# A change to a kernel

A Trainium2 kernel in Tile for eight cores. Each change is traced through the code before it is run; then its result is given, and at the end why.

## The inputs

From the reference program:

~~~python
D_MODEL = 1024
BATCH = 1
SEQ = 1024
DEPTH = 2
MIX_WIDTH = D_MODEL
ATT_WIDTH = MIX_WIDTH // 2
FOURIER_WIDTH = MIX_WIDTH - ATT_WIDTH
N_HEADS = 8
HEAD_DIM = ATT_WIDTH // (2 * N_HEADS)
V_HEAD_DIM = 2 * HEAD_DIM
N_FGROUPS = 4
FGROUP_DIM = FOURIER_WIDTH // N_FGROUPS
IN_COLS = 3 * ATT_WIDTH + FOURIER_WIDTH
D_FF = ((8 * D_MODEL + 3 * 256 - 1) // (3 * 256)) * 256
Q_BLOCK = 128
LN_EPS = 1e-5
SUBLN_EPS = 1e-5
ALPHA = (2.0 * DEPTH) ** 0.25
BETA = (8.0 * DEPTH) ** -0.25
LAMBDA_STD = 0.1
kernel_name = 'hymba_diffattn_fnet_deepnorm_encoder'
_drawn_inputs = setup_float32
def setup_float32(seed: int = 0) -> dict:
    key = jax.random.key(0)
    ks = jax.random.split(key, 16)
    f32 = jnp.float32
    nrm = lambda k, shape: jax.random.normal(k, shape, f32)
    return {
        'x': nrm(ks[0], (BATCH, SEQ, D_MODEL)),
        'ln_in_g': 1.0 + 0.01 * nrm(ks[1], (D_MODEL,)),
        'ln_in_b': 0.01 * nrm(ks[2], (D_MODEL,)),
        'w_in': nrm(ks[3], (DEPTH, D_MODEL, IN_COLS)) * D_MODEL ** -0.5,
        'lam_params': LAMBDA_STD * nrm(ks[4], (DEPTH, 4, HEAD_DIM)),
        'subln_g': 1.0 + 0.01 * nrm(ks[5], (DEPTH, V_HEAD_DIM)),
        'w_f': nrm(ks[6], (DEPTH, N_FGROUPS, FGROUP_DIM, FGROUP_DIM)) * FGROUP_DIM ** -0.5,
        'b_f': 0.01 * nrm(ks[7], (DEPTH, FOURIER_WIDTH)),
        'w_o': nrm(ks[8], (DEPTH, MIX_WIDTH, D_MODEL)) * (MIX_WIDTH ** -0.5 * BETA),
        'ln1_g': 1.0 + 0.01 * nrm(ks[9], (DEPTH, D_MODEL)),
        'ln1_b': 0.01 * nrm(ks[10], (DEPTH, D_MODEL)),
        'w_gu': nrm(ks[11], (DEPTH, D_MODEL, 2 * D_FF)) * D_MODEL ** -0.5,
        'w_down': nrm(ks[12], (DEPTH, D_FF, D_MODEL)) * (D_FF ** -0.5 * BETA),
        'ln2_g': 1.0 + 0.01 * nrm(ks[13], (DEPTH, D_MODEL)),
        'ln2_b': 0.01 * nrm(ks[14], (DEPTH, D_MODEL)),
    }
def setup_float32(seed=0):
    import zlib
    import numpy as np
    out = dict(_drawn_inputs(seed))
    spreads = {}
    factors = {'ln_in_g': 4.741,
     'ln_in_b': 2.824,
     'lam_params': 4.736,
     'subln_g': 35.763,
     'b_f': 33.919,
     'ln1_g': 3.685,
     'ln1_b': 3.479,
     'ln2_g': 3.815,
     'ln2_b': 3.603}
    for name, (base, spread) in spreads.items():
        noise = np.random.default_rng([zlib.crc32(name.encode()), seed]).standard_normal(out[name].shape)
        drawn = base * np.exp(spread * noise) if base else spread * noise
        out[name] = __import__('jax').numpy.asarray(drawn.astype(out[name].dtype))
    for name, factor in factors.items():
        out[name] = (out[name] * factor).astype(out[name].dtype)
    return out
def setup_inputs():
    return {k: jnp.asarray(v).astype(jnp.bfloat16) for k, v in setup_float32(0).items()}
~~~

## The kernel

This version passes the check below.

~~~python
import math
import numpy as np
import concourse.bass as bass
from concourse import mybir
BF = mybir.dt.bfloat16
H = mybir.dt.float16
F = mybir.dt.float32
FR = mybir.dt.float32r
AF = mybir.ActivationFunctionType
OP = mybir.AluOpType
AX = mybir.AxisListType
GROUPS = [list(range(8))]
ALPHA = (2.0 * 2) ** 0.25
EPS = 1e-5
NB = 12
def input_shard_spec():
    eight = ("core_a", "core_b", "hbm")
    return {
        "x": (None, eight, None),
        "w_f": (None, ("core_a", "core_b"), None, "hbm"),
        "b_f": (None, eight),
    }
def _tables():
    n = np.arange(1024)
    tt = np.arange(512).reshape(256, 2).T.reshape(512)
    ang = 2 * np.pi * ((np.outer(n[:512], tt)) % 1024) / 1024
    cs = np.stack([np.cos(ang) / 32, np.sin(ang) / 32])
    cs = cs.reshape(2, 4, 128, 512).transpose(2, 0, 1, 3).reshape(128, 2 * 4 * 512)
    m = np.arange(128)
    ang = 2 * np.pi * ((np.outer(m, m)) % 128) / 128
    cc = np.stack([np.cos(ang), np.sin(ang)]).transpose(1, 0, 2).reshape(128, 256) / math.sqrt(128)
    alt = np.where(n % 2 == 0, 1.0, -1.0).reshape(8, 128).T / 32
    ident = np.eye(128)
    small = np.concatenate([cc, ident, alt], 1).astype(np.float16)
    slopes = 2.0 ** -np.arange(1, 9)
    aug = np.zeros((8, 3, 3, 1024), np.float32)
    for c in range(8):
        s = slopes[c]
        aug[c, 1:, 0] = 1
        aug[c, 0, 1] = s * n
        aug[c, 0, 2] = 1
        aug[c, 1, 1] = -1
        aug[c, 1, 2] = s * n
        aug[c, 2, 1] = 1
        aug[c, 2, 2] = -s * n
    d = -2.0 * np.maximum(m[None, :] - m[:, None], 0)
    diag = np.stack([s * d for s in slopes]).astype(np.float16)
    return cs.astype(np.float16), small, aug, diag, ident.astype(np.float32)
def kernel(tc, ins, outs):
    nc = tc.nc
    V, S, G, T = nc.vector, nc.scalar, nc.gpsimd, nc.tensor
    cs_np, small_np, aug_np, diag_np, ident_np = _tables()
    cs_d = nc.inline_tensor(cs_np, name="cs_tab")
    small_d = nc.inline_tensor(small_np, name="small_tab")
    aug_d = nc.inline_tensor(aug_np, name="aug_tab")
    diag_d = nc.inline_tensor(diag_np, name="diag_tab")
    ident_d = nc.inline_tensor(ident_np, name="ident_tab")
    pid = nc.scalar.partition_id()
    from contextlib import ExitStack, contextmanager
    with ExitStack() as es:
        cp = es.enter_context(tc.sbuf_pool(name="const", bufs=1))
        wp = es.enter_context(tc.sbuf_pool(name="wring", bufs=NB))
        ap = es.enter_context(tc.sbuf_pool(name="acts", bufs=1))
        tp = es.enter_context(tc.sbuf_pool(name="tmp", bufs=3))
        pp = es.enter_context(tc.psum_pool(name="psc", bufs=1))
        cur = [None]
        def bank(pool, tag, bufs, dt=F, cols=512):
            return pool.tile([128, cols], dt, tag=tag, bufs=bufs, name="ps" + tag)
        def bA():
            return bank(cur[0], "A", 3)
        def bB():
            return bank(cur[0], "B", 3)
        def bS():
            return bank(cur[0], "S", 3, F, 1024)
        def bC():
            return bank(pp, "C", 2)
        def bCh():
            return bank(pp, "C", 2, H, 1024)
        def phase(name):
            @contextmanager
            def f():
                with tc.psum_pool(name=name, bufs=1) as p:
                    cur[0] = p
                    yield
                cur[0] = None
            return f()
        pieces = {}
        gate = [None]
        def gated(d):
            if gate[0] is not None:
                tc.add_manual_dep(d.ins, gate[0].ins.name, mybir.DependencyInfo(mybir.DependencyClass.Sync, mybir.DependencyReason.DATA), reason="gate")
            return d
        def dma(out, in_):
            return gated(nc.sync.dma_start(out=out, in_=in_))
        def wtile(key):
            t = wp.tile([128, 4096], BF, tag="w", name="w")
            pieces[key] = t
            return t
        def load_in(l, half, q):
            w = ins["w_in"][l].rearrange("(k p) n -> p k n", p=128)
            c0 = 1024 if half == "vu" else 0
            t = wtile((l, half, q))
            dma(out=t[:].rearrange("p (k n) -> p k n", k=4), in_=w[:, 4 * q:4 * q + 4, c0:c0 + 1024])
        def load_o(l):
            wa = ins["w_o"][l, 0:512].rearrange("(r p) n -> p r n", p=64)
            wf = ins["w_o"][l, 512:1024].rearrange("(r p) n -> p r n", p=64)
            for q in range(2):
                t = wtile((l, "o", q))
                tv = t[:].rearrange("p (k n) -> p k n", k=4)
                dma(out=tv[0:64], in_=wa[:, 4 * q:4 * q + 4, :])
                dma(out=tv[64:128], in_=wf[:, 4 * q:4 * q + 4, :])
        def load_ffn(l, k0, k1):
            seq = []
            wg = ins["w_gu"][l].rearrange("(k p) n -> p k n", p=128)
            wd = ins["w_down"][l].rearrange("(k p) n -> p k n", p=128)
            def gu(j):
                t = wtile((l, "gu", j))
                tv = t[:].rearrange("p (k n) -> p k n", k=8)
                dma(out=tv[:, :, 0:256], in_=wg[:, :, 256 * j:256 * j + 256])
                dma(out=tv[:, :, 256:512], in_=wg[:, :, 2816 + 256 * j:2816 + 256 * j + 256])
            def dn(i):
                t = wtile((l, "dn", i))
                n = min(4, 22 - 4 * i)
                dma(out=t[:, 0:n * 1024].rearrange("p (k n) -> p k n", k=n), in_=wd[:, 4 * i:4 * i + n, :])
            for i in range(6):
                seq += [(gu, j) for j in (2 * i, 2 * i + 1) if j < 11] + [(dn, i)]
            for f, i in seq[k0:k1]:
                f(i)
        bc = {}
        bcsrc = {"in_g": ins["ln_in_g"][:], "in_b": ins["ln_in_b"][:]}
        for l in range(2):
            for n in ("ln1_g", "ln1_b", "ln2_g", "ln2_b"):
                bcsrc[f"{n}{l}"] = ins[n][l]
        def load_bc(*keys):
            for key in keys:
                t = ap.tile([128, 1024], BF, tag="bc", bufs=4, name="bc")
                dma(out=t[:], in_=bcsrc[key].unsqueeze(0).to_broadcast([128, 1024]))
                bc[key] = t
        xt = cp.tile([128, 1024], BF, name="xt")
        nc.sync.dma_start(out=xt[:], in_=ins["x"][0])
        gbrow = []
        for key, eng in (("in_g", nc.scalar), ("in_b", nc.sync)):
            t = ap.tile([128, 1024], BF, tag="bc", bufs=4, name="bc")
            eng.dma_start(out=t[0:1, :], in_=bcsrc[key].unsqueeze(0))
            gbrow.append(t)
        identR = cp.tile([128, 128], FR, name="identR")
        ident32 = identR[:].bitcast(F)
        nc.scalar.dma_start(out=ident32, in_=ident_d[:, :])
        ones = cp.tile([1, 128], BF, name="ones")
        V.memset(ones[:], 1.0)
        load_in(0, "qk", 0)
        QK3 = cp.tile([128, 3, 1024], FR, name="QK3")
        Q, KL, KR = QK3[:, 0, :], QK3[:, 1, :], QK3[:, 2, :]
        for eng, b, k in ((G, 32, slice(0, 3)), (V, 96, slice(0, 2)), (G, 96, slice(2, 3))):
            eng.memset(QK3[b:b + 32, k].bitcast(F), 0.0)
        for b in (32, 96):
            nc.scalar.dma_start(out=QK3[b:b + 3].bitcast(F), in_=aug_d[bass.ds(pid, 1)].rearrange("o i r n -> (o r) i n"))
        load_in(0, "qk", 1)
        D = cp.tile([128, 128], H, name="D")
        nc.scalar.dma_start(out=D[:], in_=diag_d[bass.ds(pid, 1)].rearrange("o r n -> (o r) n"))
        load_in(0, "vu", 0)
        load_in(0, "vu", 1)
        small = cp.tile([128, 392], H, name="small")
        nc.sync.dma_start(out=small[:], in_=small_d[:, :])
        lamt = cp.tile([128, 256], BF, name="lamt")
        nc.sync.dma_start(out=lamt[:], in_=ins["lam_params"].rearrange("l a d -> (l a d)").unsqueeze(0).to_broadcast([128, 256]))
        wf_sb = cp.tile([128, 2, 64], BF, name="wf_sb")
        nc.sync.dma_start(out=wf_sb[:], in_=ins["w_f"].rearrange("l o c d -> c (l o) d"))
        prow = cp.tile([32, 128], BF, name="prow")
        G.memset(prow[:], 0.0)
        nc.sync.dma_start(out=prow[0:2, 0:64], in_=ins["subln_g"][:, :])
        nc.sync.dma_start(out=prow[0:2, 64:128], in_=ins["b_f"][:, :])
        nc.sync.dma_start(out=prow[2:4, 0:64], in_=ins["b_f"][:, :])
        CS = cp.tile([128, 2, 4, 512], H, name="CS")
        ident16 = small[:, 256:384]
        cch = small[:, 0:256].rearrange("p (a c) -> p a c", a=2)
        alt = small[:, 384:392]
        nhalf = cp.tile([128, 8], F, name="nhalf")
        G.memset(nhalf[:], -0.5)
        aident = cp.tile([128, 128], F, name="aident")
        G.tensor_scalar(out=aident[:], in0=ident32, scalar1=ALPHA, scalar2=None, op0=OP.mult)
        v1 = cp.tile([128, 8, 66], H, name="v1")
        G.memset(v1[:, :, 64:66], 1.0)
        v_sb = v1[:, :, 0:64]
        nmpad = []
        for i in range(2):
            t = cp.tile([128, 128], BF, name=f"nmpad{i}")
            G.memset(t[:], 0.0)
            nmpad.append(t)
        u_sb = cp.tile([128, 8, 128], H, name="u_sb")
        mixR = cp.tile([128, 8, 128], H, name="mixR")
        qsc = cp.tile([128, 1], F, name="qsc")
        V.memset(qsc[0:64, :], 32.0 ** -0.5)
        V.memset(qsc[64:128, :], 1.0)
        HALF = (slice(0, 512), slice(512, 1024))
        def halves(key):
            return [bc[key][:, h] for h in HALF]
        def warm(ps, n, lhsT, rhs):
            for _ in range(n):
                T.matmul(ps, lhsT=lhsT, rhs=rhs, start=True, stop=True)
        def ln_begin(zp, g):
            st = tp.tile([128, 3, 6], F, name="st")
            for i, (c, n, z) in enumerate(zp):
                V.bn_stats(out=st[:, i, :], in_=z)
            mv = tp.tile([128, 2], F, name="mv")
            V.bn_aggr(out=mv[:], in_=st[:, 0:len(zp), :])
            ve = tp.tile([128, 1], F, name="ve")
            V.tensor_scalar(out=ve[:], in0=mv[:, 1:2], scalar1=EPS, scalar2=None, op0=OP.add)
            rs = tp.tile([128, 1], F, name="rs")
            G.tensor_tensor(out=rs[:], in0=ve[:], in1=nhalf[:, 0:1], op=OP.pow)
            A = ap.tile([128, 1024], F, name="A")
            def centre(i):
                for c, n, z in zp:
                    if c // 512 == i:
                        V.scalar_tensor_tensor(out=A[:, c:c + n], in0=z, scalar=mv[:, 0:1], in1=g[i][:, c - 512 * i:c - 512 * i + n], op0=OP.subtract, op1=OP.mult)
            return A, rs, centre
        def ln_end(out, ln, b, i, first=True):
            A, rs, centre = ln
            if first:
                centre(i)
            V.scalar_tensor_tensor(out=out[:, HALF[i]], in0=A[:, HALF[i]], scalar=rs[:], in1=b[i], op0=OP.mult, op1=OP.add)
        def to_inproj(zh, g, b):
            ln = ln_begin(zh, g)
            hres = ap.tile([128, 1024], F, tag="hres", bufs=2, name="hres")
            hi = ap.tile([128, 8, 128], H, name="hi")
            lo = ap.tile([128, 8, 128], H, name="lo")
            pss = []
            with tc.manual_schedule(engines={mybir.EngineType.DVE}):
                for i in range(2):
                    ln_end(hres, ln, b, i)
                    ps = bC()
                    pss.append(ps)
                    for k in range(4):
                        kt = 4 * i + k
                        T.transpose(ps[:, 128 * k:128 * k + 128], hres[:, 128 * kt:128 * kt + 128], ident32)
                    S.activation(hi[:, 4 * i:4 * i + 4, :].rearrange("p k r -> p (k r)"), ps[:], AF.Copy)
            for i in range(2):
                V.tensor_tensor(
                    out=lo[:, 4 * i:4 * i + 4, :].rearrange("p k r -> p (k r)"),
                    in0=pss[i][:],
                    in1=hi[:, 4 * i:4 * i + 4, :].rearrange("p k r -> p (k r)"),
                    op=OP.subtract,
                )
            return hi, lo, hres
        def inproj(l, hi, lo, mid):
            qk = ap.tile([128, 8, 128], FR, name="qk")
            banks = [bS(), bS()]
            for half in range(2):
                w = pieces[(l, "qk", half)][:].rearrange("p (k n) -> p k n", k=4)
                for x, src in enumerate((hi, lo)):
                    for s in range(8):
                        p = banks[s // 4]
                        o = 128 * (s % 4)
                        for k in range(4):
                            for side in range(2):
                                T.matmul(
                                    p[64 * side:64 * side + 64, o:o + 128],
                                    lhsT=w[:, k, 512 * side + 64 * s:512 * side + 64 * s + 64],
                                    rhs=src[:, 4 * half + k, :],
                                    start=(half == 0 and x == 0 and s % 4 == 0 and k == 0),
                                    stop=(half == 1 and x == 1 and s % 4 == 3 and k == 3),
                                    skip_group_check=True,
                                )
            S.activation(qk[:, 0:4, :].rearrange("p s r -> p (s r)"), banks[0][:, 0:512], AF.Copy, scale=qsc[:])
            V.tensor_scalar(out=qk[:, 4:8, :].rearrange("p s r -> p (s r)"), in0=banks[1][:, 0:512], scalar1=qsc[:], scalar2=None, op0=OP.mult)
            pat = "R p S f -> S p R f"
            v3 = lambda t, b: t[b:b + 32, :].rearrange("p (r f) -> p r f", r=8)
            with tc.collective(replica_groups=GROUPS, shared_outs=[v1[:], u_sb[:], QK3[:]], sems=3) as cc:
                n = [0, 0]
                for m, dst, p0 in ((0, Q, 0), (0, KL, 64), (1, KR, 64)):
                    for c in range(2):
                        n[m] += cc.remote_dma_broadcast_einops(v3(dst, 64 * c), qk[p0 + 32 * c:p0 + 32 * c + 32], remote_sem=cc.sems[m], rearrange=pat)
                trig = cc.last_trigger
                if l == 0:
                    gate[0] = trig
                    for a in range(2):
                        dma(out=CS[:, a].rearrange("p k n -> p (k n)"), in_=cs_d[:, 2048 * a:2048 * a + 2048])
                    gate[0] = None
                mid()
                pv, pu = bS()[:, 0:512], bS()[:, 0:512]
                for kt in range(8):
                    w = pieces[(l, "vu", kt // 4)][:].rearrange("p (k n) -> p k n", k=4)
                    for i, p in enumerate((pv, pu)):
                        T.matmul(p, lhsT=hi[:, kt, :], rhs=w[:, kt % 4, 512 * i:512 * i + 512], start=kt == 0, stop=kt == 7)
                vs = ap.tile([128, 8, 64], H, name="vs")
                us = ap.tile([128, 8, 128], H, name="us")
                usv = us[:].rearrange("p (g h) c -> p g h c", h=2)
                puv = pu.rearrange("p (g c) -> p g c", g=4)
                S.activation(usv[:, :, 0, :], puv, AF.Copy)
                V.tensor_copy(vs[:], pv.rearrange("p (s d) -> p s d", s=8))
                G.tensor_copy(usv[:, :, 1, :], usv[:, :, 0, :])
                cc.wait_inc(cc.sems[0], n[0], acquire=[QK3[:, 0:2]])
                m = cc.remote_dma_broadcast_einops(v_sb, vs[:], remote_sem=cc.sems[2], rearrange=pat)
                m += cc.remote_dma_broadcast_einops(u_sb[:], us[:], remote_sem=cc.sems[2], rearrange=pat)
                trig = cc.last_trigger
                cc.wait_inc(cc.sems[1], n[1], acquire=[QK3[:, 2:3]])
                cc.wait_inc(cc.sems[2], m, acquire=[v1[:], u_sb[:]])
            return trig
        def fourier_weights(l):
            ab = ap.tile([128, 2, 128], H, tag="ab", bufs=2, name="ab")
            ps = bC()
            for i in range(2):
                T.matmul(ps[:, 64 * i:64 * i + 64], lhsT=cch[:, i, :], rhs=wf_sb[:, l, :], start=True, stop=True)
            for i in range(2):
                V.tensor_copy(ab[:, 0, 64 * i:64 * i + 64], ps[:, 0:64])
                V.tensor_scalar(out=ab[:, 1, 64 * i:64 * i + 64], in0=ps[:, 64:128], scalar1=2.0 * i - 1, scalar2=None, op0=OP.mult)
            return ab
        def attention(l, ab, mixT, hi, hres):
            hi4 = hi[:, 0:4, :].rearrange("p k r -> p (k r)")
            st = {}
            def fourier_g(a):
                if a is None:
                    uf = ap.tile([128, 2, 4, 128], H, name="uf")
                    G.tensor_tensor(out=uf[:, 0], in0=u_sb[:, 0:4, :], in1=u_sb[:, 4:8, :], op=OP.add)
                    G.tensor_tensor(out=uf[:, 1], in0=u_sb[:, 0:4, :], in1=u_sb[:, 4:8, :], op=OP.subtract)
                    st["uf"] = uf
                    st["g"] = ap.tile([128, 2, 512], H, name="g"), tp.tile([128, 1], H, name="g5")
                    return
                uf = st["uf"]
                g, g5 = st["g"]
                pg = bC()
                if a == 4:
                    for kt in range(4):
                        T.matmul(pg[:, 0:1], lhsT=uf[:, 0, kt, :], rhs=alt[:, kt:kt + 1], start=kt == 0, stop=kt == 3)
                    S.activation(g5[:], pg[:, 0:1], AF.Copy)
                    return
                a, e = a // 2, a % 2
                o = slice(256 * e, 256 * e + 256)
                for kt in range(4):
                    T.matmul(pg[:, 0:256], lhsT=uf[:, e, kt, :], rhs=CS[:, a, kt, o], start=kt == 0, stop=kt == 3)
                S.activation(g[:, a, o], pg[:, 0:256], AF.Copy)
            def fourier_y():
                g, g5 = st["g"]
                b0, b1 = pT[0:64, 2 + l:3 + l], pT[64:128, l:l + 1]
                m = mixT[64:128].rearrange("p s r -> p (s r)")
                py = bS()
                ev, od, p6 = py[:, 0:256], py[:, 512:768], py[:, 768:769]
                for p, e in ((ev, 0), (od, 1)):
                    for a in range(2):
                        T.matmul(p, lhsT=ab[:, a, :], rhs=g[:, a, 256 * e:256 * e + 256], start=a == 0, stop=a == 1, skip_group_check=True)
                T.matmul(p6, lhsT=ab[:, 0, :], rhs=g5[:], start=True, stop=True, skip_group_check=True)
                for e, p in ((0, ev), (1, od)):
                    S.activation(m[:, e:512:2], p[0:64], AF.Identity, bias=b0)
                    S.activation(m[:, 1022 + e:512:-2], p[64:128, 1 - e:256], AF.Identity, bias=b1)
                S.activation(m[:, 512:513], p6[64:128], AF.Identity, bias=b1)
            def nat(t, h):
                if h == 0:
                    st["nm", t] = tp.tile([128, 2, 2], BF, name="nm")
                ps = bS()
                q = slice(128 * t, 128 * t + 128)
                lo_, hi_, mid = 512 * h, 512 * h + 512, 128 * t + 128
                diag = t // 4 == h
                for c in range(2):
                    if diag:
                        o = 512 * c + 128 * (t % 4)
                        T.matmul(ps[:, o:o + 128], lhsT=ident16, rhs=D[:], start=True, stop=False, skip_group_check=True)
                seg = []
                if mid > lo_:
                    seg.append((KL, lo_, min(hi_, mid)))
                if mid < hi_:
                    seg.append((KR, max(lo_, mid), hi_))
                for i, (kk, a, b) in enumerate(seg):
                    for c in range(2):
                        r = slice(64 * c, 64 * c + 64)
                        T.matmul(ps[:, 512 * c + a - lo_:512 * c + b - lo_], lhsT=Q[r, q], rhs=kk[r, a:b], start=i == 0 and not diag, stop=i == len(seg) - 1, skip_group_check=True)
                st["n", t, h] = ps
            def rowmax(t, h):
                nm = st["nm", t]
                V.tensor_reduce(out=nm[:, h, :], in_=st["n", t, h][:].rearrange("p (c k) -> p c k", c=2), axis=AX.X, op=OP.max, negate=True)
                if h == 1:
                    V.tensor_tensor(out=nmpad[t % 2][:, 32:128:64], in0=nm[:, 0, :], in1=nm[:, 1, :], op=OP.min)
            def qaug(blk):
                W = 128 * len(blk)
                q0 = 128 * blk[-1]
                ps = bC()
                T.matmul(ps[:, 0:W], lhsT=identR[:], rhs=Q[:, q0:q0 + W], start=True, stop=False, skip_group_check=True)
                for t in blk:
                    o = 128 * t - q0
                    T.matmul(ps[:, o:o + 128], lhsT=nmpad[t % 2][:], rhs=ident16, start=False, stop=t == blk[-1], skip_group_check=True)
                qa = tp.tile([128, 256], FR, tag="qa", bufs=2, name="qa")
                S.activation(qa[:, 0:W], ps[:, 0:W], AF.Copy)
                P = ap.tile([128, 4096], H, tag="P", bufs=2, name="P")
                J = 512 // W
                P = P[:, 0:16 * W].rearrange("p (u c j q) -> p u c j q", c=2, j=J, q=W)
                for t in blk:
                    st["blk", t] = qa, P, J, 128 * t - q0
                st["qa", blk] = qa, P, J, q0, W
            def expT(blk, u):
                qa, P, J, q0, W = st["qa", blk]
                ps = bS()
                first = [True, True]
                def mm(c, out, **kw):
                    T.matmul(out, start=first[c], skip_group_check=True, **kw)
                    first[c] = False
                for j in range(J):
                    kt = J * u + j
                    if kt in blk:
                        for c in range(2):
                            o = 512 * c + W * j + 128 * kt - q0
                            mm(c, ps[:, o:o + 128], lhsT=D[:], rhs=ident16, stop=False)
                for j in range(J):
                    kt = J * u + j
                    nr = min(max(128 * kt - q0, 0), W)
                    for kk, a, b in ((KR, 0, nr), (KL, nr, W)):
                        for c in range(2):
                            if a < b:
                                r = slice(64 * c, 64 * c + 64)
                                o = 512 * c + W * j
                                mm(c, ps[:, o + a:o + b], lhsT=kk[r, 128 * kt:128 * kt + 128], rhs=qa[r, a:b], stop=j == J - 1 and b == W)
                S.activation(P[:, u].rearrange("p c j q -> p (c j q)"), ps[:], AF.Exp)
            def pv(t, kts=range(8), pair=0):
                if 0 in kts:
                    st["pv", t] = st["pv", t + 1][:, 130:260] if pair else bC()[:]
                ps = st["pv", t]
                _, P, J, o = st["blk", t]
                for kt in kts:
                    for c in range(2):
                        T.matmul(ps[:, 65 * c:65 * c + 65], lhsT=P[:, kt // J, c, kt % J, o:o + 128], rhs=v1[:, kt, 0:65], start=kt == 0 and c == 0, stop=kt == 7 and c == 1, skip_group_check=True)
            def on_tile(t):
                on = st.setdefault("on", {})
                if t // 2 not in on:
                    on[t // 2] = tp.tile([128, 2, 64], H, name="on")
                return st["on"][t // 2][:, t % 2, :]
            def post(t):
                pvw = st["pv", t][:, 0:130].rearrange("p (c d) -> p c d", c=2)
                e = tp.tile([128, 1], F, name="e")
                cf = tp.tile([128, 1], F, name="cf")
                t1 = tp.tile([128, 64], F, name="t1")
                o = tp.tile([128, 64], F, name="o")
                pvs = tp.tile([128, 2, 65], F, name="pvs")
                V.tensor_copy(pvs[:], pvw)
                r1 = tp.tile([128, 1], F, name="r1")
                V.reciprocal(r1[:], pvw[:, 1, 64:65])
                l0 = pvs[:, 0, 64:65]
                G.tensor_scalar(out=cf[:], in0=r1[:], scalar1=l0, scalar2=neglam[:, l:l + 1], op0=OP.mult, op1=OP.mult)
                G.tensor_scalar(out=t1[:], in0=pvs[:, 1, 0:64], scalar1=cf[:], scalar2=None, op0=OP.mult)
                G.tensor_tensor(out=o[:], in0=t1[:], in1=pvs[:, 0, 0:64], op=OP.add)
                G.tensor_scalar(out=e[:], in0=l0, scalar1=l0, scalar2=EPS, op0=OP.mult, op1=OP.mult)
                st["o", t] = o, e
            def post2(t):
                o, e = st["o", t]
                ss = tp.tile([128, 1], F, name="ss")
                junk = tp.tile([128, 64], F, name="junk")
                S.activation(junk[:], o[:], AF.Square, accum_out=ss[:])
                ve = tp.tile([128, 1], F, name="ve2")
                rs = tp.tile([128, 1], F, name="rs2")
                G.tensor_scalar(out=ve[:], in0=ss[:], scalar1=1.0 / 64, scalar2=e[:], op0=OP.mult, op1=OP.add)
                G.tensor_tensor(out=rs[:], in0=ve[:], in1=nhalf[:, 0:1], op=OP.pow)
                G.tensor_scalar(out=on_tile(t), in0=o[:], scalar1=rs[:], scalar2=None, op0=OP.mult)
            def fast(*ts):
                w = {}
                for t in ts:
                    pvw = st["pv", t][:, 0:130].rearrange("p (c d) -> p c d", c=2)
                    w[t] = (pvw, pvw[:, 0, 64:65], pvw[:, 1, 64:65]) + tuple(tp.tile([128, n], F, name=nm) for n, nm in ((1, "cf"), (64, "t1"), (64, "o"), (1, "e"), (64, "junk"), (1, "ss"), (1, "ve2"), (1, "rs2")))
                for t in ts:
                    pvw, l0, l1, cf, t1, o, e, junk, ss, ve, rs = w[t]
                    V.tensor_scalar(out=cf[:], in0=l0, scalar1=neglam[:, l:l + 1], scalar2=None, op0=OP.mult)
                for t in ts:
                    pvw, l0, l1, cf, t1, o, e, junk, ss, ve, rs = w[t]
                    V.tensor_scalar(out=e[:], in0=l0, scalar1=l1, scalar2=EPS ** 0.5, op0=OP.mult, op1=OP.mult)
                for t in ts:
                    pvw, l0, l1, cf, t1, o, e, junk, ss, ve, rs = w[t]
                    V.tensor_scalar(out=t1[:], in0=pvw[:, 1, 0:64], scalar1=cf[:], scalar2=None, op0=OP.mult)
                for t in ts:
                    pvw, l0, l1, cf, t1, o, e, junk, ss, ve, rs = w[t]
                    V.scalar_tensor_tensor(out=o[:], in0=pvw[:, 0, 0:64], scalar=l1, in1=t1[:], op0=OP.mult, op1=OP.add)
                for t in ts:
                    pvw, l0, l1, cf, t1, o, e, junk, ss, ve, rs = w[t]
                    V.scalar_tensor_tensor(out=junk[:], in0=o[:], scalar=1.0 / 64, in1=o[:], op0=OP.mult, op1=OP.mult, accum_out=ss[:])
                for t in ts:
                    pvw, l0, l1, cf, t1, o, e, junk, ss, ve, rs = w[t]
                    V.scalar_tensor_tensor(out=ve[:], in0=e[:], scalar=e[:], in1=ss[:], op0=OP.mult, op1=OP.add)
                    G.tensor_tensor(out=rs[:], in0=ve[:], in1=nhalf[:, 0:1], op=OP.pow)
                    st["f", t] = o, rs
            def fast2(*ts):
                for t in ts:
                    o, rs = st["f", t]
                    V.tensor_scalar(out=on_tile(t), in0=o[:], scalar1=rs[:], scalar2=None, op0=OP.mult)
            def oT(j, act=False):
                ps = bCh()
                for t in range(2):
                    T.transpose(ps[0:64, 128 * t:128 * t + 128], st["on"][j][:, t, :], ident16)
                out = mixT[0:64, 2 * j:2 * j + 2, :].rearrange("p s r -> p (s r)")
                if act:
                    S.activation(out, ps[0:64, 0:256], AF.Copy, scale=gsub[:, l:l + 1])
                else:
                    V.tensor_scalar(out=out, in0=ps[0:64, 0:256], scalar1=gsub[:, l:l + 1], scalar2=None, op0=OP.mult)
            def alpha(half):
                z = bS()
                zp = [(0, 512, z[:, 0:512])] if half == 0 else [(512, 256, z[:, 0:256]), (768, 256, z[:, 512:768])]
                for c, n, p in zp:
                    T.matmul(p, lhsT=aident[:], rhs=hres[:, c:c + n], start=True, stop=False, skip_group_check=True)
                st.setdefault("z", []).extend(zp)
            def dummy(n):
                warm(bC()[:], n, ident16, hi4)
            E = mybir.EngineType
            with tc.manual_schedule(engines={E.PE, E.Activation, E.DVE}):
                B7, B65, B43, B21, B0 = (7,), (6, 5), (4, 3), (2, 1), (0,)
                main = {
                    2: [(qaug, B7)],
                    3: [(expT, B7, 0)],
                    4: [(expT, B7, 1)],
                    6: [(qaug, B65)],
                    7: [(expT, B65, 0)],
                    8: [(expT, B65, 1), (post2, 7)],
                    9: [(expT, B65, 2)],
                    10: [(qaug, B43), (expT, B65, 3)],
                    11: [(expT, B43, 0)],
                    12: [(expT, B43, 1)],
                    13: [(expT, B43, 2)],
                    14: [(qaug, B21), (expT, B43, 3), (post2, 6)],
                    15: [(expT, B21, 0), (post2, 5)],
                    16: [(expT, B21, 1)],
                }
                extra = {
                    1: [(dummy, 5), (fourier_g, None)],
                    4: [(pv, 7)],
                    5: [(post, 7), (fourier_g, 0)],
                    6: [(fourier_g, 1)],
                    7: [(fourier_g, 2)],
                    8: [(fourier_g, 3)],
                    10: [(fourier_g, 4)],
                    11: [(pv, 6)],
                    12: [(post, 6), (pv, 5)],
                    13: [(post, 5)],
                    15: [(pv, 4), (pv, 3, range(8), 1), (qaug, B0), (fast, 4, 3)],
                    17: [(expT, B21, 2), (oT, 3), (fast2, 4, 3), (expT, B21, 3), (expT, B0, 0), (oT, 2), (expT, B0, 1)],
                    18: [(pv, 2), (pv, 1, range(8), 1), (fast, 2, 1), (pv, 0), (fast, 0)],
                    19: [(fourier_y,), (alpha, 0), (fast2, 2, 1), (oT, 1, True)],
                    21: [(fast2, 0), (oT, 0, True), (alpha, 1)],
                }
                for k in range(22):
                    if k < 16:
                        nat(7 - k // 2, k % 2)
                        rowmax(7 - k // 2, k % 2)
                    if k == 16:
                        for f, *a in main[16]:
                            f(*a)
                    for f, *a in extra.get(k - 1, ()):
                        f(*a)
                    if k < 16:
                        for f, *a in main.get(k, ()):
                            f(*a)
                for f, *a in extra[21]:
                    f(*a)
            return st["z"]
        def oproj(l, zb, mixT):
            pat = "R p S f -> S p R f"
            with tc.collective(replica_groups=GROUPS, shared_outs=[mixR[:]], sems=1) as cc:
                n = cc.remote_dma_broadcast_einops(mixR[64:128], mixT[64:128], remote_sem=cc.sems[0], rearrange=pat)
                n += cc.remote_dma_broadcast_einops(mixR[0:64], mixT[0:64], remote_sem=cc.sems[0], rearrange=pat)
                trig = cc.last_trigger
                cc.wait_inc(cc.sems[0], n, acquire=[mixR[:]])
            for c, n, z in zb:
                for r in range(8):
                    w = pieces[(l, "o", r // 4)][:].rearrange("p (k n) -> p k n", k=4)
                    T.matmul(z, lhsT=mixR[:, r, :], rhs=w[:, r % 4, c:c + n], start=False, stop=r == 7, skip_group_check=True)
            warm(bS()[:, 0:512], 10, mixR[:, 0, :], mixR[:, 0:4, :].rearrange("p k r -> p (k r)"))
            return zb, trig
        def ffn(l, ln):
            b = halves(f"ln1_b{l}")
            t16 = ap.tile([128, 1024], H, name="t16")
            h1T = ap.tile([128, 8, 128], H, name="h1T")
            hres = ap.tile([128, 1024], F, tag="hres", bufs=2, name="hres")
            with tc.manual_schedule(engines={mybir.EngineType.DVE}):
                for i in range(2):
                    ln_end(t16, ln, b, i)
                    ps = bCh()
                    for k in range(4):
                        kt = 4 * i + k
                        T.transpose(ps[:, 128 * k:128 * k + 128], t16[:, 128 * kt:128 * kt + 128], ident16)
                    out = h1T[:, 4 * i:4 * i + 4, :].rearrange("p k r -> p (k r)")
                    if i == 0:
                        S.activation(out, ps[:, 0:512], AF.Copy)
                    else:
                        V.tensor_copy(out, ps[:, 0:512])
                for i in range(2):
                    ln_end(hres, ln, b, i, False)
            es2.close()
            es3.enter_context(phase("pmm"))
            acc = [(c, n, bB()[:, 0:n]) for c, n in ((0, 512), (512, 256), (768, 256))]
            def gu(j):
                p = bA()
                w = pieces[(l, "gu", j)][:].rearrange("p (k n) -> p k n", k=8)
                for kt in range(8):
                    T.matmul(p[:], lhsT=h1T[:, kt, :], rhs=w[:, kt, :], start=kt == 0, stop=kt == 7)
                th = tp.tile([128, 256], F, tag="th", bufs=2, name="th")
                S.activation(th[:], p[:, 0:256], AF.Tanh, scale=0.5)
                x1 = tp.tile([128, 256], F, tag="x1", bufs=2, name="x1")
                V.scalar_tensor_tensor(out=x1[:], in0=th[:], scalar=1.0, in1=p[:, 0:256], op0=OP.add, op1=OP.mult)
                act = tp.tile([128, 256], H, name="act")
                V.scalar_tensor_tensor(out=act[:], in0=x1[:], scalar=0.5, in1=p[:, 256:512], op0=OP.mult, op1=OP.mult)
                return act
            def tr(j):
                ps = bCh()
                for i in range(2):
                    T.transpose(ps[:, 128 * i:128 * i + 128], acts[j][:, 128 * i:128 * i + 128], ident16)
                aT = tp.tile([128, 256], H, name="aT")
                S.activation(aT[:], ps[:, 0:256], AF.Copy)
                aTs[j] = aT
            def down(j, which=(0, 1, 2)):
                for i in range(2):
                    kt = 2 * j + i
                    w = pieces[(l, "dn", kt // 4)][:].rearrange("p (k n) -> p k n", k=4)
                    for x in which:
                        c, n, p = acc[x]
                        T.matmul(p, lhsT=aTs[j][:, 128 * i:128 * i + 128], rhs=w[:, kt % 4, c:c + n], start=kt == 0, stop=kt == 21)
            acts, aTs = {}, {}
            zs = ap.tile([128, 1024], F, tag="zs", bufs=1, name="zs")
            with tc.manual_schedule(engines={mybir.EngineType.PE}):
                for j in range(11):
                    acts[j] = gu(j)
                    if j >= 1:
                        tr(j - 1)
                    if 2 <= j < 10:
                        down(j - 2)
                down(8, (0,))
                down(9, (0,))
                tr(10)
                down(8, (1, 2))
                down(10, (0,))
                down(9, (1, 2))
                down(10, (1,))
                down(10, (2,))
                if l == 0:
                    warm(bA()[:], 14, h1T[:, 0, :], h1T[:, 0:4, :].rearrange("p k r -> p (k r)"))
            zp = []
            for c, n, p in acc:
                V.scalar_tensor_tensor(out=zs[:, c:c + n], in0=hres[:, c:c + n], scalar=ALPHA, in1=p, op0=OP.mult, op1=OP.add)
                zp.append((c, n, zs[:, c:c + n]))
            es3.close()
            return zp
        abs_ = []
        def setup():
            nonlocal neglam, gsub, pT
            prow32 = cp.tile([32, 128], F, name="prow32")
            G.tensor_copy(prow32[:], prow[:])
            pps = bC()
            T.transpose(pps[:, 0:32], prow32[:], ident32[0:32, 0:32])
            pT = cp.tile([128, 32], F, name="pT")
            V.tensor_copy(pT[:], pps[:, 0:32])
            lsum = cp.tile([128, 4], F, name="lsum")
            lprod = cp.tile([128, 4, 32], F, name="lprod")
            lv = lamt[:].rearrange("p (m k d) -> p m k d", m=4, k=2)
            V.tensor_tensor(out=lprod[:], in0=lv[:, :, 0, :], in1=lv[:, :, 1, :], op=OP.mult)
            V.tensor_reduce(out=lsum[:], in_=lprod[:], axis=AX.X, op=OP.add)
            lexp = cp.tile([128, 2, 2], F, name="lexp")
            S.activation(lexp[:].rearrange("p a b -> p (a b)"), lsum[:], AF.Exp)
            neglam = cp.tile([128, 2], F, name="neglam")
            V.tensor_tensor(out=neglam[:], in0=lexp[:, :, 1], in1=lexp[:, :, 0], op=OP.subtract)
            gsub = cp.tile([64, 2], F, name="gsub")
            for k in range(2):
                li = 0.8 - 0.6 * math.exp(-0.3 * k)
                V.tensor_scalar(out=neglam[:, k:k + 1], in0=neglam[:, k:k + 1], scalar1=-li, scalar2=None, op0=OP.add)
                V.tensor_scalar(out=gsub[:, k:k + 1], in0=pT[0:64, k:k + 1], scalar1=1.0 - li, scalar2=None, op0=OP.mult)
            abs_.extend(fourier_weights(k) for k in range(2))
        neglam = gsub = pT = None
        es2, es3 = ExitStack(), ExitStack()
        es2.enter_context(phase("pattn"))
        gb = []
        for row in gbrow:
            ps = bS()
            gb.append([ps[:, h] for h in HALF])
            for h in HALF:
                T.matmul(ps[:, h], lhsT=ones[:], rhs=row[0:1, h], start=True, stop=True)
        warm(bC()[:], 2, xt[:, 0:128], xt[:, 0:512])
        hi, lo, hres = to_inproj([(512 * i, 512, xt[:, HALF[i]]) for i in range(2)], gb[0], gb[1])
        for l in range(2):
            gate[0] = inproj(l, hi, lo, setup if l == 0 else lambda: None)
            load_bc(f"ln1_g{l}", f"ln1_b{l}", f"ln2_g{l}", f"ln2_b{l}")
            load_o(l)
            load_ffn(l, 0, 6)
            gate[0] = None
            mixT = ap.tile([128, 8, 128], H, name="mixT")
            zb = attention(l, abs_[l], mixT, hi, hres)
            zh, gate[0] = oproj(l, zb, mixT)
            load_ffn(l, 6, 17)
            if l == 0:
                for half, q in (("qk", 0), ("qk", 1), ("vu", 0), ("vu", 1)):
                    load_in(1, half, q)
            gate[0] = None
            ln = ln_begin(zh, halves(f"ln1_g{l}"))
            zh = ffn(l, ln)
            if l == 0:
                es2.enter_context(phase("pattn"))
                hi, lo, hres = to_inproj(zh, halves("ln2_g0"), halves("ln2_b0"))
        ln = ln_begin(zh, halves("ln2_g1"))
        yo = ap.tile([128, 1024], BF, name="yo")
        ov = outs[0][0].rearrange("(r p) f -> p r f", p=128)
        evs = [wp.tile([128, 4096], BF, tag="w", name="w") for _ in range(2)]
        evs = [t[:].rearrange("p (r f) -> p r f", r=8) for t in evs]
        with tc.collective(replica_groups=GROUPS, shared_outs=evs, sems=2) as cc:
            for h in range(2):
                ln_end(yo, ln, halves("ln2_b1"), h)
                n = cc.remote_dma_broadcast_einops(evs[h], yo[:, HALF[h]], remote_sem=cc.sems[h], repeat="R p f -> S p R f")
                cc.wait_inc(cc.sems[h], n, acquire=[evs[h]])
                nc.sync.dma_start(out=ov[:, :, HALF[h]], in_=evs[h])
~~~

## The check

Each version is built for the chip and then run in the instruction-level simulator with its race detector on. The run must end, and the outputs must be finite and agree with the reference within bounds. A version can fail by a data race, a semaphore race, a deadlock, NaN or inf, wrong values, a read of memory that it has not written, or a refusal by the build. The simulator fills memory that was never written with NaN and refuses most reads of bytes that still belong to an earlier tile. Tile gives a tile its slot at its first write; tiles of one tag take their slots in the order in which the code first writes them, while other ready work may be reordered; a deadlock over slots is found when the kernel is built.

## Change 1, to the kernel above

~~~diff
--- before.py
+++ after.py
@@ -2,6 +2,8 @@
 import numpy as np
 import concourse.bass as bass
 from concourse import mybir
+from concourse.libnrt import CoreAddress, get_dma_mask_from_physical
+from concourse.replica_groups import logical_to_physical_core_id
 BF = mybir.dt.bfloat16
 H = mybir.dt.float16
 F = mybir.dt.float32
@@ -689,9 +691,24 @@
         ov = outs[0][0].rearrange("(r p) f -> p r f", p=128)
         evs = [wp.tile([128, 4096], BF, tag="w", name="w") for _ in range(2)]
         evs = [t[:].rearrange("p (r f) -> p r f", r=8) for t in evs]
+        for h in range(2):
+            ln_end(yo, ln, halves("ln2_b1"), h)
         with tc.collective(replica_groups=GROUPS, shared_outs=evs, sems=2) as cc:
-            for h in range(2):
-                ln_end(yo, ln, halves("ln2_b1"), h)
-                n = cc.remote_dma_broadcast_einops(evs[h], yo[:, HALF[h]], remote_sem=cc.sems[h], repeat="R p f -> S p R f")
-                cc.wait_inc(cc.sems[h], n, acquire=[evs[h]])
-                nc.sync.dma_start(out=ov[:, :, HALF[h]], in_=evs[h])
+            for arm in tc.SwitchCoreId([mybir.EngineType.Pool], n=128):
+                base = arm.logical - arm.logical % 8
+                phys = [logical_to_physical_core_id(base + r, arm.node_id_4) for r in range(8)]
+                me = arm.logical % 8
+                if me == 0:
+                    cc.wait_entry_barrier(synchronizes=evs)
+                    total = sum(bin(get_dma_mask_from_physical(p, phys[0])).count("1") for p in phys[1:])
+                    for h in range(2):
+                        cc.wait_inc(cc.sems[h], total, acquire=[evs[h]])
+                else:
+                    root = CoreAddress.from_physical(phys[0])
+                    mask = get_dma_mask_from_physical(phys[me], phys[0])
+                    for h in range(2):
+                        cc.remote_dma(evs[h][:, me, :], yo[:, HALF[h]], remote_sem=cc.sems[h], pid=root.pnc, routing_id=root.rid, dma_engine_mask=mask)
+        for h in range(2):
+            nc.sync.dma_start(out=ov[:, 0, HALF[h]], in_=yo[:, HALF[h]])
+        for h in range(2):
+            nc.sync.dma_start(out=ov[:, 1:8, HALF[h]], in_=evs[h][:, 1:8, :])
~~~

### Trace

1. The diff, hunk by hunk.
 - Imports: adds `CoreAddress`, `get_dma_mask_from_physical`, `logical_to_physical_core_id`. No buffers.
 - `ln_end(yo, ln, halves("ln2_b1"), h)` moves out of the collective into its own loop; it touches `yo`, `A`, `rs`, `mv`, `zs` and two `bc` tiles.
 - The two `remote_dma_broadcast_einops` calls, their two `wait_inc` and the two output DMAs of `evs[h]` are removed.
 - A `tc.SwitchCoreId([Pool], n=128)` has one arm per logical core. Arm 0 of each eight waits on `cc.sems[0..1]`; the other seven send `yo[:, HALF[h]]` to `evs[h][:, me, :]` on the root.
 - After the collective there are four sync DMAs: `ov[:, 0, HALF[h]]` from `yo`, and `ov[:, 1:8, HALF[h]]` from `evs[h][:, 1:8, :]`.

2. The moved `ln_end`. Trip h=0 runs `centre(0)`, then writes `yo[:, 0:512]`; h=1 runs `centre(1)`, then writes `yo[:, 512:1024]`. `zh` has pieces (0,512), (512,256), (768,256), so `c // 512 == i` selects one piece, then two, which covers `A` completely. The operands are the same as before and the move only puts both halves ahead of the sends. `yo` is fully written on every core before it is read.

3. Shapes. `evs[h]` is a [128, 4096] bf16 tile viewed as [128, 8, 512]. `evs[h][:, me, :]` is [128, 512], and `yo[:, HALF[h]]` is [128, 512] bf16. `ov[:, 0, HALF[h]]` is [128, 512] and `ov[:, 1:8, HALF[h]]` is [128, 7, 512]. `evs[h][:, 1:8, :]` is [128, 7, 512]. Each pair agrees in dtype and shape, and no DMA touches PSUM. Row block r of `ov` is rows 128r to 128r+127, which is the sending core's token block, so core 0's own block is r=0. This closes for core 0.

4. Semaphores on the root. Does the wait count match the increments? For half h the senders are me=1..7, each with `mask = get_dma_mask_from_physical(phys[me], phys[0])`. The root adds the set bits of that function over `phys[1:]` with the same argument order. The Trainium skill states that each participating DMA engine posts its own +1 after its data, so a sum of engines is the right form of count, provided that the remote primitive posts one per mask bit; its body is not printed. `cc.sems[0]` receives only half 0 and `cc.sems[1]` only half 1, so increments of the two halves cannot be mixed, and the wait takes the full total of all seven senders. No missing increment is visible.

5. Can a sender write the root's slot too early? `evs` take slots of the `w` ring, formerly holding weight tiles. The root calls `cc.wait_entry_barrier(synchronizes=evs)` explicitly, since it sends nothing. The senders call only `cc.remote_dma`. The earlier collectives also have no explicit barrier call before their first send, so the send path is where the entry handshake would sit; its code is left out. Nothing printed shows a cycle: the root waits for seven senders, and no sender waits for a data semaphore. `evs` are declared in `shared_outs`, which ties them to the collective.

6. Is there a conflict between the sends and the local stores of `yo`? Both only read `yo`, so the order between them is free. The root's output DMA of `evs` comes after `wait_inc(..., acquire=[evs[h]])` in arm 0. That orders arrival before the read on the root.

7. Now the non-root cores, taking core 3. Its arm has me=3 and executes two sends whose destination is core 0's SBUF, because `pid=root.pnc, routing_id=root.rid`. No line writes core 3's own `evs`. The question is who writes `evs[h][:, 1:8, :]` on core 3 before the last loop reads it.
 - In the old code every core was a receiver of `remote_dma_broadcast_einops(evs[h], ...)`, with a `wait_inc` on every core, so all eight blocks were filled locally.
 - In the new code the only receiver is `phys[0]`. Cores 1 to 7 have neither an incoming write nor a local write; their arms contain no `wait_inc` either.

8. Are the final DMAs restricted to the root? The loop
 `for h in range(2): nc.sync.dma_start(out=ov[:, 1:8, HALF[h]], in_=evs[h][:, 1:8, :])`
 stands at the indentation of the `with`, outside both the switch and `if me == 0`. The switch names only the Pool engine, and the sync queue runs the same stores on each core. Core 3 therefore issues a read of 7*512 bf16 elements per partition, 7168 bytes, from each of two `evs` tiles.

9. What do those bytes hold on core 3? Layer 1 passed weight tiles through the 12 `w` slots; the `dn` and `gu` pieces were the last occupants. The slots are handed to `evs` with no write following on this core. Under the check, most reads of bytes still belonging to an earlier tile are refused, and memory never written counts as NaN. Could `shared_outs` or the entry barrier write them? A barrier and a declaration carry no data; whether the simulator also re-labels ownership there is not printed. Even so, a re-label does not give the missing values of blocks 1 to 7. `yo` is not a substitute source for blocks 1 to 7.

10. Does the change avoid this for block 0? Yes: on the root no send targets `evs[h][:, 0, :]`, and the store takes block 0 from `yo` and blocks 1:8 from `evs`, so each byte read on the root is written. That care holds for the root alone. On core 3 the block-0 store also puts core 3's own rows into `ov[:, 0]`, where rows 0 to 127 belong. If the outputs of that core are compared, those values are wrong as well. If only core 0's output is compared, they do no harm, but the read of step 9 remains an access that the simulator makes on core 3.

11. Order between faults. The read in step 9 happens when the DMA executes, before any comparison of outputs. It does not depend on the schedule: no ordering of core 3's work puts a write into its `evs`. The comparison of wrong rows comes after the run ends.

12. Weighing. The moved normalisation closes by step 2, the root's counts by step 4, and the root's reads by steps 6 and 10. The unclosed place is the unconditional read of `evs[h][:, 1:8, :]` on the seven senders, whose slots received nothing after the last weight tiles. The forecast is a refused read of stale or unwritten memory on a non-root core. Wrong or non-finite values there rank second. The remaining doubt is whether the collective's handling of `shared_outs` counts those tiles as written on every core and only the root's output is compared, in which case the version would pass.

Verdict before the run: it reads memory that it has not written, or goes out of bounds (chance of passing: 30 in 100).

### Result

The version read memory that it had not written, or went out of bounds.

~~~text
concourse.bass_interp.WorkerFailure: Worker process crashed during simulation: 2 (exit code 1), 4 (exit code 1), 6 (exit code 1), 8 (exit code 1)
Worker 2 raised RuntimeError: Attempt to read data for sbuf tensor w_3048 (id: 415) accessed memory that's potentially conflicting with
- w_2670 (line 98, id: 345)
(The other workers' errors are in this exception's `raised`, and on stderr.)
~~~

## Trying a fix

Steps 7 to 9 found this fault. The read tile w_3048 is likely one of the `evs` slots, w_2670 the earlier tile on its bytes. Only root cores receive, so the stores belong in the `me == 0` arm, on Pool, the engine that `SwitchCoreId` names; step 10's block-0 store moves too.

~~~diff
--- before.py
+++ after.py
@@ -704,4 +704,6 @@
                     for h in range(2):
                         cc.wait_inc(cc.sems[h], total, acquire=[evs[h]])
+                        nc.gpsimd.dma_start(out=ov[:, 0, HALF[h]], in_=yo[:, HALF[h]])
+                        nc.gpsimd.dma_start(out=ov[:, 1:8, HALF[h]], in_=evs[h][:, 1:8, :])
                 else:
                     root = CoreAddress.from_physical(phys[0])
@@ -709,6 +711,2 @@
                     for h in range(2):
                         cc.remote_dma(evs[h][:, me, :], yo[:, HALF[h]], remote_sem=cc.sems[h], pid=root.pnc, routing_id=root.rid, dma_engine_mask=mask)
-        for h in range(2):
-            nc.sync.dma_start(out=ov[:, 0, HALF[h]], in_=yo[:, HALF[h]])
-        for h in range(2):
-            nc.sync.dma_start(out=ov[:, 1:8, HALF[h]], in_=evs[h][:, 1:8, :])
~~~

No sender reads `evs` any more, and on the root each store of blocks 1 to 7 waits for its arm's announced total. The first risk is that the outputs of all cores are compared, since senders now store nothing. The second is that `total` differs from the increments that `remote_dma` makes, or that the build dislikes a local DMA inside the arm. Passing is somewhat more likely than not. Chance of passing: 64 in 100.

The patched version passed the check.

The run confirms that the fault goes once the senders no longer read `evs`; the patch, not run on a chip, removes exactly those reads. It gives up the sync queue for these four stores, and the senders' own outputs: they store nothing into `ov`, and the check passed without it. Moving the two block-0 stores was not needed for the message and was not tested alone.

## Why change 1 failed

The deciding rule is the check's: most reads of bytes that still belong to an earlier tile are refused, this one among them. A join makes later readers wait for counts, but it writes no bytes, so it could not stand in for the missing data on a sender. In the removed code the broadcast made every core a receiver of all eight blocks, which protected the read.

On a chip (not run) the code shows a sender copying stale weights into blocks its own output never gets right in the failing or the patched version, while the root's blocks come from the sends: only the checker objects.

The trace in hindsight. Steps 7 to 9 decided it, and they hold. The last 12 `w` tiles before `evs` are all `gu` or `dn`, as step 9 says.

Step 1 is false in "waits on `cc.sems[0..1]`": `cc.wait_inc` executes nothing by default, and later accesses to `evs` wait. So step 5's "the root waits for seven senders" holds for the root's output DMAs of `evs` and not for the arm. Step 5 is also false in "no sender waits for a data semaphore": in the failing version the reads of `evs` after the join wait for the root's total on a sender too, and the join pads the sender's count up to it. In the patched version those reads stand in the root's arm and wait for that arm's count.

The doubt in steps 9 and 12 is settled: `shared_outs` does not count the tiles as written. The patched version passed although its senders store nothing into `ov`, so the check did not need their outputs, and step 10's wrong rows there would have done no harm. Step 4 rested on the unprinted send primitive, step 5 on the unprinted entry handshake.

To carry over. When a broadcast to all cores becomes a gather to one root, check every read of the receive buffer that stands outside the root's arm: on the other cores some line must still write those bytes, or the read must move into that arm.
